# A change to a kernel

A Trainium2 kernel in raw Bass. Each change is traced through the code before it is run; then its result is given, and at the end why.

## The inputs

From the reference program:

~~~python
D_MODEL = 1024
BATCH = 1
SEQ = 512
DEPTH = 1
DEC_BATCH = 8
DEC_SEQ = 1
PAST_LEN = 2048
PAGE_SIZE = 128
HEAD_DIM = 64
MIX_WIDTH = D_MODEL
SGU_GROUPS = (MIX_WIDTH // 2) // HEAD_DIM
ATT_HEADS = (MIX_WIDTH // 2) // HEAD_DIM
SGU_WIDTH = SGU_GROUPS * HEAD_DIM
ATT_WIDTH = ATT_HEADS * HEAD_DIM
PROJ_COLS = 2 * SGU_WIDTH + 3 * ATT_WIDTH
CHUNK = 128
BLOCK = 128
DILATED_PATTERNS = ((128, 1), (512, 4), (2048, 16))
MAX_WINDOW = 2048
ROPE_THETA = 10000.0
N_EXPERT_GROUPS = 4
EXPERTS_PER_GROUP = 8
N_EXPERTS = N_EXPERT_GROUPS * EXPERTS_PER_GROUP
EXPERT_TOP_K = 2
D_EXPERT = 128
EPS = 1e-6
kernel_name = "hybrid_sgu_dilated_attn_hmoe_step"
_drawn_inputs = setup_inputs
def setup_inputs(seed: int = 0) -> dict:
    key = jax.random.key(seed)
    ks = jax.random.split(key, 20)
    f32 = jnp.float32
    nrm = lambda k, shape, scale: jax.random.normal(k, shape, f32) * scale
    buf = min(MAX_WINDOW, PAST_LEN)
    return {
        "x_prompt": nrm(ks[0], (BATCH, SEQ, D_MODEL), 1.0),
        "x_sample": nrm(ks[1], (DEC_BATCH, DEC_SEQ, D_MODEL), 1.0),
        "cache_win_k": nrm(ks[2], (DEPTH, DEC_BATCH, buf, ATT_HEADS, HEAD_DIM), 1.0),
        "cache_win_v": nrm(ks[3], (DEPTH, DEC_BATCH, buf, ATT_HEADS, HEAD_DIM), 1.0),
        "ln1_g": 1.0 + nrm(ks[4], (DEPTH, D_MODEL), 0.02),
        "w_in": nrm(ks[5], (DEPTH, D_MODEL, PROJ_COLS), D_MODEL ** -0.5),
        "sgu_norm_g": 1.0 + nrm(ks[6], (DEPTH, SGU_GROUPS, HEAD_DIM), 0.02),
        "sgu_w": nrm(ks[7], (DEPTH, SGU_GROUPS, CHUNK, CHUNK), CHUNK ** -0.5),
        "sgu_b": 1.0 + nrm(ks[8], (DEPTH, SGU_GROUPS, CHUNK), 0.02),
        "w_out": nrm(ks[9], (DEPTH, MIX_WIDTH, D_MODEL), MIX_WIDTH ** -0.5),
        "ln2_g": 1.0 + nrm(ks[10], (DEPTH, D_MODEL), 0.02),
        "w_router_group": nrm(ks[11], (DEPTH, D_MODEL, N_EXPERT_GROUPS), D_MODEL ** -0.5),
        "b_router_group": nrm(ks[12], (DEPTH, N_EXPERT_GROUPS), 0.01),
        "w_router_expert": nrm(ks[13], (DEPTH, D_MODEL, N_EXPERTS), D_MODEL ** -0.5),
        "b_router_expert": nrm(ks[14], (DEPTH, N_EXPERTS), 0.01),
        "w_gate": nrm(ks[15], (DEPTH, N_EXPERTS, D_MODEL, D_EXPERT), D_MODEL ** -0.5),
        "w_up": nrm(ks[16], (DEPTH, N_EXPERTS, D_MODEL, D_EXPERT), D_MODEL ** -0.5),
        "w_down": nrm(ks[17], (DEPTH, N_EXPERTS, D_EXPERT, D_MODEL), D_EXPERT ** -0.5),
        "lnf_g": 1.0 + nrm(ks[18], (D_MODEL,), 0.02),
    }
def setup_inputs(seed=0):
    import zlib
    import numpy as np
    out = dict(_drawn_inputs(seed))
    spreads = {}
    factors = {'sgu_norm_g': 2.786, 'ln2_g': 2.704, 'b_router_expert': 5.683, 'lnf_g': 2.908}
    for name, (base, spread) in spreads.items():
        noise = np.random.default_rng([zlib.crc32(name.encode()), seed]).standard_normal(out[name].shape)
        drawn = base * np.exp(spread * noise) if base else spread * noise
        out[name] = __import__('jax').numpy.asarray(drawn.astype(out[name].dtype))
    for name, factor in factors.items():
        out[name] = (out[name] * factor).astype(out[name].dtype)
    return out
~~~

## The kernel

This version passes the check below. Parts that the changes do not touch are left out, as marked.

~~~python
from contextlib import ExitStack
import numpy as np
import concourse.bass as bass
from concourse import mybir
F32 = mybir.dt.float32
I32 = mybir.dt.int32
F16 = mybir.dt.float16
ALU = mybir.AluOpType
ACT = mybir.ActivationFunctionType
AX = mybir.AxisListType.X
P = 128
D = 1024
KD = D // P
SEQ = 512
NS = 8
NT = SEQ // P + 1
HEADS, HD = 8, 64
W = HEADS * HD
PAST = 2048
DILATIONS = (1, 4, 16)
NPAT = len(DILATIONS)
NG, EPG = 4, 8
NE = NG * EPG
FE = 128
CAP = 64
# ... lines 26 to 31 stand in the diff
NEG = -1e30
H_UP, W_UP = 16.0, 64.0
UNDO = 1.0 / (H_UP * W_UP)
# ... lines 35 to 40 left out
C_ROPE = C_MASK + 4 * P
C_LTRI = C_ROPE + 2 * NT * HD
C_IOTA = C_LTRI + P
C_M100 = C_IOTA + TOTAL
C_ECODE = C_M100 + EPG
C_VAL = C_ECODE + NE
# ... lines 47 to 53 left out
def constants():
# ... lines 55 to 65 left out
    for t in range(NT):
        pos = (t * P + r if t < NT - 1 else np.full(P, PAST)).astype(np.float32)
        ang = (pos[:, None] * inv[None, :]).astype(np.float32).astype(np.float64)
        at = C_ROPE + t * HD
# ... lines 70 to 76 left out
    for k in range(2):
        for t in range(NT):
            at = C_VAL + 2 * (k * NT + t)
# ... lines 80 to 82 left out
    for part in range(2):
# ... lines 84 to 97 left out
GROUP_AT = {"u": 0, "va": W, "q": 2 * W, "k": 3 * W, "v": 4 * W}
W_ORDER = ["q", "k", "va", "v", "u"]
# ... lines 100 to 106 left out
TURN_BANK = [n % 2 for n in range(TURNS.index(("sgu", 0)))] + [1] * (NT - 1)
# ... lines 108 to 137 left out
def build(nc, x_prompt, x_sample, cache_k, cache_v, ln1_g, w_in, sgu_g, sgu_wt, sgu_w, sgu_bt, sgu_b,
# ... lines 139 to 141 left out
    q_dram = nc.dram_tensor("sample_q", (NS, W), F32, kind="Internal").ap()
    y2_dram = nc.dram_tensor("expert_rows", (2 * ROWS, D), F32, kind="Internal").ap()
    with ExitStack() as ctx:
        def sb(name, shape, dt=F32):
            return ctx.enter_context(nc.sbuf_tensor(name, shape, dt))
        def sem(name):
            return ctx.enter_context(nc.semaphore(name))
# ... lines 149 to 159 stand in the diff
        ltri = sb("ltri", [P, P])
        iota = sb("iota", [P, TOTAL])
        small = sb("small", [P, EPG + NE + 4 * NT + HEADS + NS + NS * HEADS + 1])
        sT = sb("sT", [P, NPAT, NS * HEADS])
        wr = sb("wr", [P, KD, NG + NE])
        rbias = sb("rbias", [P, NG + NE])
        negm = sb("negm", [P, 32])
        den = sb("den", [P, 32])
        stat = sb("stat", [P, 72])
        epsc = sb("epsc", [P, 1])
        flag = sb("flag", [P, 1], I32)
        def cut(base, at, *shape):
            n = int(np.prod(shape))
            v = base[:, at:at + n]
            if len(shape) == 2:
                return v.rearrange("p (a b) -> p a b", a=shape[0])
# ... lines 176 to 181 stand in the diff
        val = small[:, o:o + 4 * NT].rearrange("p (a v) -> p a v", v=2)
        o += 4 * NT
        hm2, bind2 = small[:, o:o + HEADS], small[:, o + HEADS:o + HEADS + NS]
# ... lines 185 to 187 left out
        qT = cut(big, 0, 4, SEQ)
        kT = cut(big, 2048, 4, SEQ)
        mask = cut(big, 4096, 512)
        qn = cut(big, 4608, 2, W)
        qs = cut(big, 5632, W)
        kn = cut(big, 6144, NT, W)
        vn = cut(big, 8704, NT, W)
# ... lines 195 to 198 left out
        diag = cut(big, 13312, NS * HEADS)[0:NS * HEADS]
        own = cut(big, 13376, NS * HEADS)[0:NS]
        vsplit = big[:, 13440:14976].bitcast(F16).rearrange("p (s a n) -> p s a n", s=2, a=NPAT)
        attT = big[:, 15872:17920].bitcast(F16).rearrange("p (a c n) -> p a c n", a=2, c=4)
        sqt = cut(big, 17920, W)
        hbuf = cut(big, 15872, 2, D)
        vv = cut(big, 18432, NT, W)
        uu = cut(big, 20992, NT, W)
        cos = cut(big, 23552, NT, HD)
        sin = cut(big, 23552 + NT * HD, NT, HD)
        bcol = cut(big, 24192, HEADS)
        w00 = cut(big, 24200, HEADS)[0:NS]
        b0 = cut(big, 24208, HEADS)[0:NS]
# ... lines 212 to 230 stand in the diff
        qb = cut(att, 3072, 2, 512)
        rtmp = cut(att, 0, W)
        vr = cut(vring, 0, 2, NPAT, W)
        h2n = cut(vring, 0, 2, D)
        wt = h2T
        gvb = gv[:, 0:W]
        sall = gv[0:NS * HEADS, 0:NPAT * P + 1]
        at = [0]
        def route(*shape):
            n = int(np.prod(shape))
            v = cut(att, at[0], *shape)
# ... lines 242 to 247 stand in the diff
        gpick = route(NT, NG)
        gidx = route(NT)
        lmul = route(NT, NE)
        sel = route(NT, EPG)
        sel2 = route(NT, EPG)
        pickt = route(NT, EPG)
        m12 = route(2, NT)
# ... lines 255 to 274 stand in the diff
        x_in = [sem(f"x_in{t}") for t in range(NT)]
        gain_in = sem("gain_in")
        ident_in, rope_in, mask_in, consts_in, gv_in, wt_in, wt_mask = [
            sem(n) for n in ("ident_in", "rope_in", "mask_in", "consts_in", "gv_in", "wt_in", "wt_masked")]
        w_loaded = [[sem(f"w_piece{i}_in_{place}") for i in range(PIECES)] for place in "ab"]
        kq_in = [sem(f"keys_and_q_in{i}") for i in range(2)]
        q_stored = sem("q_stored")
        v_in = [sem(f"v_in{i}") for i in range(2)]
        squares, h_ready = sem("squares"), sem("h_ready")
        tp_ready, tp_free_a, tp_free_d = sem("tp_ready"), sem("tp_free_scalar"), sem("tp_free_vector")
        turn_high, w_high, w_split, fin_high = sem("turn_high"), sem("w_high"), sem("w_split"), sem("fin_high")
        va_sum, va_root = sem("va_sum"), sem("va_root")
        acc_ready, free_d, free_a = sem("acc_ready"), sem("acc_free_vector"), sem("acc_free_scalar")
        q_ready, k_ready = sem("q_ready"), sem("k_ready")
        s_ready, masked_s, exp_done, p_scaled, p_turned, pt_copied, pv_done, att_high, att_low = [
            sem(n) for n in ("s_ready", "masked_s", "exp_done", "p_scaled", "p_turned", "pt_copied", "pv_done",
                             "att_high", "att_low")]
        ones_set, eps_set, rooted = sem("ones_set"), sem("eps_set"), sem("rooted")
        prods, sums = sem("prods"), sem("sums")
        self_s, st_ready, sall_ready, sexp, sp_ready, stb_ready, ptm_zeroed, ptm_ready, sample_pv, heads_masked, fin_ready, fin_copied, v_high, v_split = [
            sem(n) for n in ("self_s", "st_ready", "sall_ready", "sexp", "sp_ready", "stb_ready", "ptm_zeroed", "ptm_ready",
                             "sample_pv", "heads_masked", "fin_ready", "fin_copied", "v_high", "v_split")]
        va_ready, sgu_s_ready = sem("va_ready"), sem("sgu_s_ready")
        sq2, h2_ready, r_done = sem("sq2"), sem("h2_ready"), sem("router_done")
        h2w = [sem(f"h2_written{t}") for t in range(NT)]
        dv, dv_more = sem("vector_step"), sem("vector_step_more_rounds")
        gexp_in, gexp, eexp_in, eexp = sem("gexp_in"), sem("gexp"), sem("eexp_in"), sem("eexp")
# ... lines 302 to 316 stand in the diff
        xs = x_sample.rearrange("b a d -> (b a) d")
        w_in_v = w_in.rearrange("a (k p) n -> (a p) k n", p=P)
        w_out_v = w_out.rearrange("a (k p) n -> (a p) k n", p=P)
        gate_v = [w[0].rearrange("e (p k) f -> p e (k f)", k=KD) for w in (w_gate, w_up)]
        down_v = w_down[0].rearrange("e p n -> p e n")
# ... lines 322 to 327 left out
        def left(eng, unit):
            scalar, count = evacuated(UNIT[unit])
            eng.wait_ge(free_a if scalar else free_d, count)
# ... lines 331 to 341 stand in the diff
            sp.dma_start(x[:, 0, :], xp[0]).then_inc(x_in[0], 16)
            sp.dma_start(x[:, 1, :], xp[1]).then_inc(x_in[1], 16)
            def load_w(n):
                if n == 4:
                    sp.wait_ge(self_s, 1)
                    sp.wait_ge(tp_ready, TURN[("k", NT - 2)] + 1)
                    sp.wait_ge(out_k, 32)
                elif n >= 1:
                    sp.wait_ge(w_split, PIECES * n)
                if n < 5:
                    at = GROUP_AT[W_ORDER[n]]
                    src = w_in_v[:, :, at:at + W]
# ... lines 354 to 357 left out
            def load_k(b):
                if b >= 2:
                    sp.wait_ge(prods, b - 1)
# ... lines 361 to 383 left out
            sp.dma_start(iota[:, :], const[:, C_IOTA:C_IOTA + TOTAL]).then_inc(consts_in, 16)
# ... lines 385 to 411 left out
                load_v(b)
            sp.wait_ge(masked_s, len(TASKS))
            sp.wait_ge(s_ready, len(TASKS))
# ... lines 415 to 422 stand in the diff
            sp.wait_ge(tp_ready, TURN[("sgu", NT - 1)] + 1)
            sp.wait_ge(out_k, 32)
# ... lines 425 to 463 stand in the diff
                for k in range(2):
                    at = k * ROWS + t * P
                    sp.dma_start(rows[0:n, t, k], y2_dram[at:at + n, :]).then_inc(rows_in[t], 16)
            for i, t in enumerate(LAST_ORDER):
                sp.wait_ge(y_ready, i + 1)
                sp.dma_start(yp[t] if t < NT - 1 else ys, x[0:rows_of(t), t, :]).then_inc(y_out, 16)
            sp.wait_ge(y_out, 16 * NT)
        @block.gpsimd
        def _(pool):
# ... lines 473 to 476 left out
            for b in range(NS):
                if b == 3:
                    pool.wait_ge(k_ready, NT)
                    pool.dma_start(kp, kn[:, 0:4, :]).then_inc(out_k, 16)
                    pool.dma_start(k_sample.rearrange("a b t h d -> (a b t) (h d)"), kn[0:NS, 4, :]).then_inc(out_k, 16)
# ... lines 482 to 484 left out
                nc.gpsimd.tensor_tensor(
                    prod[:, :, :], kring[:, b % 2],
                    qb[:, b % 2, :].unsqueeze(1).to_broadcast([P, NPAT, W]), ALU.mult).then_inc(prods, 1)
            pool.wait_ge(prods, NS)
# ... lines 489 to 493 left out
            pool.dma_start(sgu_v_sample.rearrange("a b t h d -> (a b t) (h d)"), vn[0:NS, 4, :]).then_inc(out_s, 16)
            left(pool, ("v", NT - 1))
            pool.dma_start(vp, vv[:, 0:4, :]).then_inc(out_v, 16)
            pool.dma_start(v_sample.rearrange("a b t h d -> (a b t) (h d)"), vv[0:NS, 4, :]).then_inc(out_v, 16)
            for t in range(NT):
                pool.wait_ge(h2_ready, t + 1)
                pool.dma_start(h2_dram[t * P:t * P + rows_of(t), :], h2n[0:rows_of(t), t % 2, :]).then_inc(h2w[t], 16)
# ... lines 501 to 503 left out
            for t in range(NT):
                pool.wait_ge(h2w[t], 16)
            pool.wait_ge(tab_ready, 1)
            def gather(n, b, first=False):
                if not first:
                    pool.wait_ge(turned, n - 1)
                nc.gpsimd.tensor_copy(idxg[:, b:b + 1], tab[:, bass.ds(n, 1)]).then_inc(gidx_copied, 1)
                pool.wait_ge(gidx_copied, n + 1)
                nc.gpsimd.indirect_dma_start(
                    out=xg[:, b, :], out_offset=None, in_=h2_dram,
# ... lines 514 to 547 stand in the diff
        def _(act):
            act.dma_start(gain[:, :], ln1_g.partition_broadcast(P)).then_inc(gain_in, 16)
            act.dma_start(ident[:, :], const[:, C_IDENT:C_IDENT + P]).then_inc(ident_in, 16)
            def turn(unit, dst):
# ... lines 552 to 554 left out
                src = tp[TURN_BANK[n]][:, 0:4 * m].rearrange("p (c m) -> p c m", c=4)
                nc.scalar.activation(dst, src, ACT.Copy).then_inc(tp_free_a, 1)
            def turn_split(unit, dst):
# ... lines 558 to 561 left out
                nc.scalar.activation(dst, src, ACT.Copy, scale=H_UP).then_inc(turn_high, 1)
            def split_high(n, i):
# ... lines 564 to 566 left out
                nc.scalar.activation(wg[:, n % 2, 0, 2 * i:2 * i + 2, :], pieces(n)[i], ACT.Copy,
                                     scale=W_UP).then_inc(w_high, 1)
# ... lines 569 to 602 left out
            def copy_unit(unit, dst):
                n = UNIT[unit]
                act.wait_ge(acc_ready, n + 1)
                nc.scalar.activation(dst, acc[n % 2][0:dst.shape[0], 0:W], ACT.Copy, scale=UNDO).then_inc(free_a, 1)
# ... lines 607 to 609 left out
            def va(t):
# ... lines 611 to 616 left out
                nc.scalar.activation(sqt[0:rows], z, ACT.Square, scale=UNDO * HD ** -0.5).then_inc(free_a, 1)
# ... lines 618 to 631 left out
            def copy_pt(n):
# ... lines 633 to 636 left out
                nc.scalar.activation(pt_sb[:, n % 2, 0:width], ptb[:, 0:width], ACT.Copy).then_inc(pt_copied, 1)
            def high_v(b):
# ... lines 639 to 643 left out
                nc.scalar.activation(vsplit[:, 0], vr[:, b % 2], ACT.Copy, scale=V_UP).then_inc(v_high, 1)
            def high_att(t):
                act.wait_ge(pv_done, 4 * (t + 1))
                nc.scalar.activation(attT[:, 0, :, cols(t)], ovb[:, :].rearrange("p (c m) -> p c m", c=4), ACT.Copy,
                                     scale=H_UP).then_inc(att_high, 1)
# ... lines 649 to 674 left out
            nc.scalar.activation(hT[:, 0, 4:8, cols(NT - 1)], fin.rearrange("p (c b) -> p c b", c=4),
                                 ACT.Copy, scale=H_UP * UNDO_PV).then_inc(fin_high, 1)
# ... lines 677 to 681 left out
            def square2(t):
# ... lines 683 to 685 left out
                if t >= 2:
                    act.wait_ge(h2w[t - 2], 16)
# ... lines 688 to 691 left out
            def turn_h2(t):
                if t >= 1:
                    act.wait_ge(r_done, t)
                else:
                    act.wait_ge(acc_ready, UNIT[("mix", 3)] + 1)
                for c in range(2):
                    turn(("h2", 2 * t + c), h2T[:, 4 * c:4 * c + 4, 0:rows_of(t)])
            for t in range(NT):
                square2(t)
                turn_h2(t)
            act.wait_ge(gexp_in, 1)
# ... lines 703 to 769 stand in the diff
                nc.scalar.activation(hflat[0:n, 0:D], x[0:n, t, :], ACT.Square, scale=D ** -0.5,
                                     accum_out=stat[0:n, 24 + t:25 + t]).then_inc(sq3, 1)
                root(sq3, i + 1, stat[0:n, 24 + t:25 + t])
        @block.vector
        def _(dve):
# ... lines 775 to 780 left out
            def low(unit, dst):
# ... lines 782 to 785 left out
                V.scalar_tensor_tensor(out=dst[:, 1], in0=src, scalar=H_UP, in1=dst[:, 0],
                                       op0=ALU.mult, op1=ALU.subtract).then_inc(tp_free_d, 1)
# ... lines 788 to 792 left out
            def split_low(n, i):
                dve.wait_ge(w_high, PIECES * n + i + 1)
                V.scalar_tensor_tensor(out=wg[:, n % 2, 1, 2 * i:2 * i + 2, :], in0=pieces(n)[i], scalar=W_UP,
                                       in1=wg[:, n % 2, 0, 2 * i:2 * i + 2, :],
                                       op0=ALU.mult, op1=ALU.subtract).then_inc(w_split, 1)
# ... lines 798 to 804 left out
            def rope(kind, t):
# ... lines 806 to 811 left out
                half = HD // 2
# ... lines 813 to 819 left out
                V.tensor_tensor(t3[:, :, half:HD], z[:, :, 0:half], tb(sin, half, HD), ALU.mult).then_inc(free_d, 1)
# ... lines 821 to 823 left out
            def sum_prod(b):
                dve.wait_ge(prods, b + 1)
# ... lines 826 to 872 left out
            def low_att(t):
                dve.wait_ge(att_high, t + 1)
                V.scalar_tensor_tensor(out=attT[:, 1, :, cols(t)], in0=ovb[:, :].rearrange("p (c m) -> p c m", c=4),
                                       scalar=H_UP, in1=attT[:, 0, :, cols(t)],
                                       op0=ALU.mult, op1=ALU.subtract).then_inc(att_low, 1)
# ... lines 878 to 913 left out
            def sample_probs():
# ... lines 915 to 917 left out
                dve.wait_ge(prods, NS)
                V.tensor_scalar(diag, ident[0:R, 0:R], sall[:, NPAT * P:], None, ALU.mult).then_inc(sp_ready, 1)
            def sample_columns():
# ... lines 921 to 930 left out
                V.tensor_scalar(own, tp[1][0:NS, NPAT * R:(NPAT + 1) * R], P_UP * V_UP, None, ALU.mult).then_inc(ptm_ready, 1)
            def mix(j):
                u = UNIT[("mix", j)]
                dve.wait_ge(acc_ready, u + 1)
                for g in range(2):
                    cols_ = slice((2 * j + g) * HD, (2 * j + g + 1) * HD)
                    src = acc[u % 2][:, g * 256:(g + 1) * 256].rearrange("p (t n) -> p t n", t=4)
                    last = V.scalar_tensor_tensor(out=uu[:, 0:4, cols_], in0=src,
                                                  scalar=bcol[:, 2 * j + g:2 * j + g + 1], in1=uu[:, 0:4, cols_],
                                                  op0=ALU.add, op1=ALU.mult)
                last.then_inc(free_d, 1)
# ... lines 942 to 946 left out
            for n in range(len(TASKS)):
# ... lines 948 to 960 left out
                for b in VALUE_AFTER.get(n, []):
                    dve.wait_ge(v_high, b + 1)
                    V.scalar_tensor_tensor(out=vsplit[:, 1], in0=vr[:, b % 2], scalar=V_UP, in1=vsplit[:, 0],
                                           op0=ALU.mult, op1=ALU.subtract).then_inc(v_split, 1)
# ... lines 965 to 981 left out
            V.tensor_tensor(h8(masked), h8(tp[0][:, :]), g8(hm2), ALU.mult).then_inc(heads_masked, 1)
            low_att(NT - 2)
            dve.wait_ge(fin_high, 1)
            V.scalar_tensor_tensor(out=hT[:, 1, 4:8, cols(NT - 1)], in0=fin.rearrange("p (c b) -> p c b", c=4),
                                   scalar=H_UP * UNDO_PV, in1=hT[:, 0, 4:8, cols(NT - 1)],
                                   op0=ALU.mult, op1=ALU.subtract).then_inc(fin_copied, 1)
# ... lines 988 to 1019 left out
            dve.wait_ge(r_done, NT)
# ... lines 1021 to 1025 left out
            V.tensor_tensor(ge, L4, over_t(gmax, NG), ALU.subtract).then_inc(gexp_in, 1)
# ... lines 1027 to 1044 left out
            V.tensor_tensor(ex, m12[:, 1, :], m12[:, 0, :], ALU.subtract).then_inc(eexp_in, 1)
# ... lines 1046 to 1074 left out
            dve.wait_ge(h2w[NT - 1], 16)
            dve.wait_ge(h2w[NT - 2], 16)
            V.tensor_tensor(onehot_p, over_r(iota[:, 0:P], 2 * NT), over_t(r1, P), ALU.is_equal)
            def tables(part, a, b, bank, chain):
# ... lines 1079 to 1087 left out
                dve.wait_ge(tabs, part + 1)
                src = bank[:, 0:2 * m].rearrange("p (v n) -> p v n", v=2)
                tt = tabtmp[:, 0:2 * m].rearrange("p (v n) -> p v n", v=2)
                step(V.tensor_scalar(tt, src, 0.0, FAR, ALU.is_equal, ALU.mult), chain)
                dst = tab.rearrange("p (v n) -> p v n", v=2)[:, :, a:b]
                V.scalar_tensor_tensor(out=dst, in0=src, scalar=-1.0, in1=tt, op0=ALU.add, op1=ALU.add).then_inc(tab_ready, 1)
            tables(0, 0, PAIRS, tp[0], dv)
# ... lines 1095 to 1141 stand in the diff
                n = rows_of(t)
                xt = x[0:n, t, :]
                dve.wait_ge(rows_in[t], 32)
                step(V.scalar_tensor_tensor(out=xt, in0=rows[0:n, t, 0], scalar=gates[0:n, 0, t:t + 1], in1=xt,
                                            op0=ALU.mult, op1=ALU.add))
                V.scalar_tensor_tensor(out=xt, in0=rows[0:n, t, 1], scalar=gates[0:n, 1, t:t + 1], in1=xt,
# ... lines 1148 to 1162 left out
        def _(pe):
            T = nc.tensor
            def turns(unit, parts):
                n = TURN[unit]
                bank = TURN_BANK[n]
                if bank in TURN_BANK[:n]:
                    before = n - 1 - TURN_BANK[:n][::-1].index(bank)
                    wait_turned_out(pe, TURNS[before])
# ... lines 1171 to 1249 left out
            def turn_scores():
# ... lines 1251 to 1255 left out
                T.matmul(tp[0][0:R, 384:392], bindT, stat[0:NS, 32:40], start=True, stop=True).then_inc(st_ready, 1)
            def turn_probs():
# ... lines 1258 to 1260 left out
                T.matmul(tp[1][0:NS, NPAT * R:(NPAT + 1) * R], bind, diag, start=True, stop=True).then_inc(stb_ready, 1)
            def sample_values(b, p_):
# ... lines 1263 to 1267 left out
                first, last = b + p_ == 0, b == NS - 1 and p_ == NPAT - 1
# ... lines 1269 to 1318 left out
            def router(t):
# ... lines 1320 to 1324 left out
                ins.then_inc(r_done, 1)
# ... lines 1326 to 1329 left out
            def project_out(t, half):
# ... lines 1331 to 1333 left out
                pe.wait_ge(w_split, PIECES * (6 + half))
# ... lines 1335 to 1370 left out
            def table_sums(part, a, b):
                m = b - a
                pe.wait_ge(onehots, part + 1)
                for kt in range(2 * NT):
                    n = rows_of(kt % NT)
                    ins = T.matmul(tp[part][:, 0:2 * m], onehot_p[0:n, kt, :], val_q[part][0:n, kt, :, :],
                                   start=kt == 0, stop=kt == 2 * NT - 1)
                ins.then_inc(tabs, 1)
            for t in range(NT):
                ins = T.matmul(acc[1][:, 256:256 + NE], ones[:, :], M[:, t, :], start=t == 0, stop=t == NT - 1)
            ins.then_inc(cnt_ready, 1)
            wait_turned_out(pe, ("h2", 2 * NT - 1))
            table_sums(0, 0, PAIRS)
            def turn_x(n, b):
                pe.wait_ge(x_landed[b], gathered(n, b))
# ... lines 1386 to 1452 stand in the diff
    a = {k: np.asarray(v) for k, v in inputs.items()}
    sgu_w = a["sgu_w"][0]
    feeds = {
# ... lines 1456 to 1460 left out
        "sgu_bt": a["sgu_b"][0].T, "sgu_b0": a["sgu_b"][0, :, 0],
        "w_out": a["w_out"], "ln2_g": a["ln2_g"].reshape(-1),
        "w_router": np.concatenate([a["w_router_group"][0], a["w_router_expert"][0]], 1).reshape(P, KD, NG + NE),
# ... lines 1464 to 1482 left out
~~~

## The check

Each version is built for the chip and then run in the instruction-level simulator with its race detector on. The run must end, and the outputs must be finite and agree with the reference within bounds. A version can fail by a data race, a semaphore race, a deadlock, NaN or inf, wrong values, a read of memory that it has not written, or a refusal by the build. The simulator fills memory that was never written with NaN and refuses most reads of bytes that still belong to an earlier tile.

## Change 1, to the kernel above

~~~diff
--- before.py
+++ after.py
@@ -26,6 +26,7 @@
 PAIRS = NE // 2
 ROUNDS = -(-(SEQ + NS) // CAP)
 TOTAL = ROUNDS * PAIRS
+SLOTS = 6
 ROWS = SEQ + NS
 EPS = 1e-6
 SCALE = HD ** -0.5
@@ -149,11 +150,8 @@
         x = sb("x", [P, NT, D])
         hflat = sb("tokens_split", [P, KD * (SEQ + NS)])
         wflat = sb("weights_split", [P, 2 * KD * W])
-        att = sb("att", [P, 4096])
-        vring = sb("vring", [P, 3072])
-        h2T = sb("h2T", [P, KD, P])
+        mid = sb("middle", [P, 4096 + 3072 + KD * P + 512])
         gain = sb("gain", [P, D])
-        gv = sb("gv", [P, 512])
         big = sb("big", [P, 4 * 6144])
         ident = sb("ident", [P, P])
         ones = sb("ones", [P, P])
@@ -176,6 +174,8 @@
             if len(shape) == 3:
                 return v.rearrange("p (a b c) -> p a b c", a=shape[0], b=shape[1])
             return v
+        att, vring = mid[:, 0:4096], mid[:, 4096:7168]
+        h2T, gv = cut(mid, 7168, KD, P), mid[:, 8192:8704]
         m100 = small[:, 0:EPG]
         ecode = small[:, EPG:EPG + NE]
         o = EPG + NE
@@ -212,19 +212,16 @@
         ew = big[:, :].rearrange("p (s m e n) -> p s m e n", s=4, m=3, e=2)
         hT = hflat[:, :].bitcast(F16).rearrange("p (a k n) -> p a k n", a=2, k=KD)
         wg = wflat[:, :].bitcast(F16).rearrange("p (s a k n) -> p s a k n", s=2, a=2, k=KD)
-        pieces_a = [cut(vring, 1024 * i, 2, W) for i in range(3)] + [cut(h2T[:, :, :].rearrange("p k n -> p (k n)"), 0, 2, W)]
+        pieces_a = [cut(vring, 1024 * i, 2, W) for i in range(3)] + [cut(mid, 7168, 2, W)]
         pieces_b = [cut(big, 4608 + 1024 * i, 2, W) for i in range(PIECES)]
         def pieces(n):
             return pieces_a if n < 4 else pieces_b
         once = wflat[:, 0:6144].rearrange("p (m e n) -> p m e n", m=3, e=2)
-        places = [ew[:, slot] for slot in range(4)] + [once]
+        sixth = mid[:, 2048:8192].rearrange("p (m e n) -> p m e n", m=3, e=2)
+        places = [ew[:, slot] for slot in range(4)] + [once, sixth]
         yrow = cut(wflat, 6144, 2, D)
         xg = cut(hflat, 0, 2, D)
-        xsplit = hflat[:, 2048:4096].bitcast(F16).rearrange("p (b k a c) -> p b k a c", b=2, k=KD, a=2)
-        sg = cut(vring, 2048, 2, 2 * CAP)
-        hid = cut(vring, 2304, 2, 2 * CAP)
-        idxg = vring[:, 2560:2562].bitcast(I32)
-        idxs = vring[:, 2562:2564].bitcast(I32)
+        xT = cut(hflat, 2048, 2, KD, P)
         s_sb = cut(att, 0, 2, 512)
         p_sb = cut(att, 1024, 2, 512)
         pt_sb = cut(att, 2048, 2, 512)
@@ -242,6 +239,10 @@
             at[0] += n
             return v
         onehot_p = route(NT * P).bitcast(F16).rearrange("p (a b) -> p a b", a=2 * NT)
+        r4, gates, table = route(2 * NT), route(2, NT), route(2 * TOTAL)
+        sg, hid, hidT = route(2, FE), route(2, P), route(2, P)
+        idxg, idxs = route(2).bitcast(I32), route(2).bitcast(I32)
+        assert at[0] <= 2048
         L = route(NT, NG + NE)
         gmax, gsum, gp = route(NT), route(NT), route(NT)
         ge = route(NT, NG)
@@ -255,20 +256,16 @@
         i12 = route(2, NT)
         o12 = route(2 * NT, EPG)
         ex = route(NT)
-        gates = route(2, NT)
         O = route(2, NT, NE)
         M = route(NT, NE)
         X = route(NT, NE)
         OX = route(2 * NT, NE)
-        rk, rm, r1, r2, r3, r4, rk2, rk3 = [route(2 * NT) for _ in range(8)]
-        table = route(2 * TOTAL)
-        tabtmp = route(2 * PAIRS * (ROUNDS - 1))
-        assert at[0] <= 3072
-        esplit = [v.bitcast(F16).rearrange("p (a k f) -> p a k f", a=2, k=KD) for v in (
-            att[:, 3072:4096], h2T[:, :, :].rearrange("p k n -> p (k n)"), vring[:, 0:1024], vring[:, 1024:2048])]
+        rk, rm, r1, r2, r3, rk2, rk3 = [route(2 * NT) for _ in range(7)]
+        assert at[0] <= 4096
+        tabtmp = wflat[:, 7680:7680 + 2 * PAIRS * (ROUNDS - 1)]
         tab = table.bitcast(I32)
-        val_q = [cut(vring[:, 2564:3072].bitcast(F16), 0, 2 * NT, 2, PAIRS),
-                 cut(vring[:, :].bitcast(F16), 0, 2 * NT, 2, TOTAL - PAIRS)]
+        val_q = [cut(gv[:, :].bitcast(F16), 0, 2 * NT, 2, PAIRS),
+                 cut(wflat[:, 6144:7680].bitcast(F16), 0, 2 * NT, 2, TOTAL - PAIRS)]
         banks = [ctx.enter_context(nc.psum_tensor(f"bank{i}", [P, 512], F32)) for i in range(8)]
         acc, tp, sbk, ptb, ovb = banks[0:2], banks[2:4], banks[4:6], banks[6], banks[7]
         fin = ptb[:, 512 - 4 * NS:512]
@@ -302,15 +299,15 @@
         picks, ranks, onehots, tabs, tab_ready, flag_ready, cnt_ready = [
             sem(n) for n in ("picks", "ranks", "onehots", "tabs", "tab_ready", "flag_ready", "cnt_ready")]
         zeroed = sem("zeroed")
-        gu_in = [[sem(f"{m}_in{i}") for i in range(5)] for m in ("gate", "up")]
-        down_in = [sem(f"down_in{i}") for i in range(5)]
+        gu_in = [sem(f"gate_up_in{i}") for i in range(SLOTS)]
+        down_in = [sem(f"down_in{i}") for i in range(SLOTS)]
         gidx_copied, sidx_copied = sem("gidx_copied"), sem("sidx_copied")
         x_landed = [sem(f"x_landed{i}") for i in range(2)]
         y_landed = [sem(f"y_landed{i}") for i in range(2)]
-        e_high, e_split, x_high = sem("expert_high"), sem("expert_split"), sem("x_high")
-        turned, x_split, gu_parts, silu_done, hid_done, down_done, y_copied = [
-            sem(n) for n in ("turned", "x_split", "gate_up_parts", "silu_done", "hid_done", "down_done", "y_copied")]
-        rows_ready, out_k, out_v, out_s, y_out = sem("rows_ready"), sem("out_k"), sem("out_v"), sem("out_s"), sem("y_out")
+        turned, xt_a, xt_d, gu_done, silu_done, hid_done, hid_turned, hid_copied, down_done, y_a, y_d = [
+            sem(n) for n in ("turned", "x_copied_scalar", "x_copied_vector", "gate_up_done", "silu_done", "hid_done",
+                             "hid_turned", "hid_copied", "down_done", "y_copied_scalar", "y_copied_vector")]
+        out_k, out_v, out_s, y_out = sem("out_k"), sem("out_v"), sem("out_s"), sem("y_out")
         rows_in = [sem(f"rows_in{t}") for t in range(NT)]
         mixed, sq3, y_ready = sem("mixed"), sem("sq3"), sem("y_ready")
         xp = x_prompt.rearrange("a (t p) d -> (a t) p d", p=P)
@@ -331,11 +328,10 @@
         def wait_turned_out(eng, unit):
             split, count = turned_out(TURN[unit])
             eng.wait_ge(tp_free_d if split else tp_free_a, count)
-        def gate_up_loads(sp, slot, pair):
-            for m in range(2):
-                sp.dma_start(places[slot][:, m], gate_v[m][:, bass.ds(pair, 2), :]).then_inc(gu_in[m][slot], 16)
-        def down_load(sp, slot, pair):
-            sp.dma_start(places[slot][:, 2], down_v[:, bass.ds(pair, 2), :]).then_inc(down_in[slot], 16)
+        def gate_up_load(sp, j, m):
+            sp.dma_start(places[j % SLOTS][:, m], gate_v[m][:, 2 * j:2 * j + 2, :]).then_inc(gu_in[j % SLOTS], 16)
+        def down_load(sp, j):
+            sp.dma_start(places[j % SLOTS][:, 2], down_v[:, 2 * j:2 * j + 2, :]).then_inc(down_in[j % SLOTS], 16)
         block = ctx.enter_context(nc.Block())
         @block.sync
         def _(sp):
@@ -415,8 +411,11 @@
             sp.wait_ge(self_s, 1)
             sp.wait_ge(prods, NS)
             sp.wait_ge(w_split, 7 * PIECES)
-            gate_up_loads(sp, 0, 0)
-            down_load(sp, 0, 0)
+            def whole(j):
+                gate_up_load(sp, j, 0)
+                gate_up_load(sp, j, 1)
+                down_load(sp, j)
+            whole(0)
             sp.wait_ge(sums, NS)
             sp.wait_ge(acc_ready, UNIT[("mix", 3)] + 1)
             sp.wait_ge(sgu_s_ready, 1)
@@ -425,39 +424,39 @@
             sp.wait_ge(out_s, 16)
             sp.wait_ge(fin_ready, 1)
             sp.wait_ge(h2w[0], 16)
-            gate_up_loads(sp, 1, 2)
-            down_load(sp, 1, 2)
+            whole(1)
             sp.wait_ge(out_v, 32)
             sp.wait_ge(h2w[1], 16)
-            gate_up_loads(sp, 3, 6)
-            down_load(sp, 3, 6)
+            whole(3)
             sp.wait_ge(acc_ready, UNIT[("out", 2 * NT - 1)] + 1)
-            gate_up_loads(sp, 2, 4)
-            down_load(sp, 2, 4)
-            gate_up_loads(sp, 4, 8)
-            down_load(sp, 4, 8)
-            for n in range(5, PAIRS):
-                used = n - 4 if n < 9 else n - 3
-                before = (n - 2) % 4
-                if n > 5:
-                    sp.wait_ge(gu_in[1][before], weights(n - 1, before))
-                sp.wait_ge(e_split, 4 * used)
-                gate_up_loads(sp, (n - 1) % 4, 2 * n)
-                if n > 5:
-                    sp.wait_ge(down_in[before], weights(n - 1, before))
-                sp.wait_ge(down_done, used)
-                down_load(sp, (n - 1) % 4, 2 * n)
+            whole(2)
+            whole(4)
+            for t in range(NT):
+                sp.wait_ge(h2w[t], 16)
+            gate_up_load(sp, 5, 1)
+            sp.wait_ge(r_done, NT)
+            down_load(sp, 5)
+            sp.wait_ge(tab_ready, 1)
+            gate_up_load(sp, 5, 0)
+            def reload(base, j):
+                n, gone = base + j, last_use(j)
+                sp.wait_ge(gu_done, n - (gone - 1))
+                gate_up_load(sp, j, 0)
+                gate_up_load(sp, j, 1)
+                sp.wait_ge(down_done, n - (gone - 1))
+                down_load(sp, j)
+            for j in range(SLOTS, PAIRS):
+                reload(0, j)
             sp.wait_ge(flag_ready, 1)
             more = sp.value_load(flag[0:1, 0:1], min_val=0, max_val=1)
             with sp.If(more > 0):
-                with sp.Fori(PAIRS, TOTAL - PAIRS + 1, PAIRS) as r:
-                    with sp.Fori(0, PAIRS - 3, 4) as i:
-                        for j in range(4):
-                            sp.wait_ge(e_split, (r + i + (j - 3)) * 4)
-                            gate_up_loads(sp, (j + 3) % 4, i * 2 + 2 * j)
-                            sp.wait_ge(down_done, r + i + (j - 3))
-                            down_load(sp, (j + 3) % 4, i * 2 + 2 * j)
-            sp.wait_ge(rows_ready, 1)
+                with sp.Fori(PAIRS, TOTAL - PAIRS + 1, PAIRS) as base:
+                    for j in range(PAIRS):
+                        reload(base, j)
+                for b in range(2):
+                    sp.wait_ge(y_landed[b], 8 * TOTAL)
+            for b in range(2):
+                sp.wait_ge(y_landed[b], 8 * PAIRS)
             rows = big[:, 0:2 * NT * D].rearrange("p (t k n) -> p t k n", t=NT, k=2)
             for t in LAST_ORDER:
                 n = rows_of(t)
@@ -514,34 +513,32 @@
                     in_offset=bass.IndirectOffsetOnAxis(ap=idxg[:, b:b + 1], axis=0),
                     bounds_check=n + (ROWS - 1), oob_is_err=False).then_inc(x_landed[b], 16)
             def scatter(n, b):
-                pool.wait_ge(y_copied, n + 1)
                 nc.gpsimd.tensor_copy(idxs[:, b:b + 1], tab[:, bass.ds(n + TOTAL, 1)]).then_inc(sidx_copied, 1)
                 pool.wait_ge(sidx_copied, n + 1)
+                pool.wait_ge(y_a, n + 1)
+                pool.wait_ge(y_d, n + 1)
                 nc.gpsimd.indirect_dma_start(
                     out=y2_dram, out_offset=bass.IndirectOffsetOnAxis(ap=idxs[:, b:b + 1], axis=0),
                     in_=yrow[:, b, :], in_offset=None,
                     bounds_check=n + (2 * ROWS - 1), oob_is_err=False).then_inc(y_landed[b], 16)
-            def work(first, last):
-                gather(first, 0, first == 0)
-                gather(first + 1, 1, first == 0)
-                gather(first + 2, 0)
-                with pool.Fori(first, last - 7, 4) as i:
-                    for j in range(4):
-                        gather(i + (j + 3), (j + 1) % 2)
-                        scatter(i + j, j % 2)
-                for n in range(last - 4, last):
-                    if n + 3 < last:
-                        gather(n + 3, (n + 1) % 2)
-                    scatter(n, n % 2)
+            def work(base):
+                for j in range(4):
+                    gather(base + j, j % 2, isinstance(base, int) and j < 2)
+                for j in range(PAIRS):
+                    if j + 4 < PAIRS:
+                        gather(base + (j + 4), j % 2)
+                    if j >= 2 or not isinstance(base, int):
+                        pool.wait_ge(y_landed[j % 2], base * 8 + 16 * (j // 2))
+                    scatter(base + j, j % 2)
                 for b in range(2):
-                    pool.wait_ge(y_landed[b], 8 * last)
-            work(0, PAIRS)
+                    pool.wait_ge(y_landed[b], base * 8 + 8 * PAIRS)
+            work(0)
             pool.wait_ge(flag_ready, 1)
             more = pool.value_load(flag[0:1, 0:1], min_val=0, max_val=1)
             with pool.If(more > 0):
                 pool.wait_ge(tab_ready, 2)
-                work(PAIRS, TOTAL)
-            pool.drain().then_inc(rows_ready, 1)
+                with pool.Fori(PAIRS, TOTAL - PAIRS + 1, PAIRS) as base:
+                    work(base)
             for s_, n_ in ((out_k, 32), (out_v, 32), (out_s, 16)):
                 pool.wait_ge(s_, n_)
         @block.scalar
@@ -703,67 +700,39 @@
             nc.scalar.activation(ge, ge, ACT.Exp).then_inc(gexp, 1)
             act.wait_ge(eexp_in, 1)
             nc.scalar.activation(ex, ex, ACT.Exp).then_inc(eexp, 1)
-            def high_e(n, slot, q):
-                act.wait_ge(gu_in[q // 2][slot], weights(n, slot))
-                if not isinstance(n, int) or n > 0:
-                    act.wait_ge(gu_parts, n * 4 + (q - 3))
-                nc.scalar.activation(esplit[q][:, 0], places[slot][:, q // 2, q % 2, :].rearrange("p (k f) -> p k f", k=KD),
-                                     ACT.Copy, scale=W_UP).then_inc(e_high, 1)
-            act.wait_ge(prods, NS)
-            high_e(0, 0, 0)
-            act.wait_ge(r_done, NT)
-            high_e(0, 0, 1)
-            for t in range(NT):
-                act.wait_ge(h2w[t], 16)
-            high_e(0, 0, 2)
-            high_e(0, 0, 3)
             act.wait_ge(h2_ready, NT)
             act.dma_start(gain[:, :], lnf_g.partition_broadcast(P)).then_inc(gain_in, 16)
-            def high_x(n, b):
+            def copy_x(n, b):
                 act.wait_ge(turned, n + 1)
-                for c in range(2):
-                    last = nc.scalar.activation(xsplit[:, b, 4 * c:4 * c + 4, 0, :], sbk[c][:, :].rearrange("p (k c) -> p k c", k=4),
-                                                ACT.Copy, scale=H_UP)
-                last.then_inc(x_high, 1)
+                nc.scalar.activation(xT[:, b, 0:4, :], sbk[0][:, :].rearrange("p (k c) -> p k c", k=4),
+                                     ACT.Copy).then_inc(xt_a, 1)
             def silu(n, b):
-                act.wait_ge(gu_parts, n * 4 + 2)
-                nc.scalar.activation(sg[:, b], ptb[:, 0:2 * CAP], ACT.Silu, scale=UNDO).then_inc(silu_done, 1)
+                act.wait_ge(gu_done, n + 1)
+                nc.scalar.activation(sg[:, b], (ptb, ovb)[b][:, 0:FE], ACT.Silu).then_inc(silu_done, 1)
+            def copy_hidden(n, b):
+                act.wait_ge(hid_turned, n + 1)
+                nc.scalar.activation(hidT[:, b], (ptb, ovb)[b][:, 2 * FE:2 * FE + P], ACT.Copy).then_inc(hid_copied, 1)
             def copy_y(n, b, first=False):
                 act.wait_ge(down_done, n + 1)
                 if not first:
                     act.wait_ge(y_landed[b], scattered(n, b))
-                for half in range(2):
-                    last = nc.scalar.activation(yrow[:, b, half * 512:(half + 1) * 512], (acc, tp)[b][half][:, :], ACT.Copy)
-                last.then_inc(y_copied, 1)
-            def middle(n, b, slot, first=False):
-                high_e(n + 1, slot, 0)
-                silu(n, b)
-                high_x(n + 1, 1 - b)
-                high_e(n + 1, slot, 1)
-                copy_y(n, b, first)
-                high_e(n + 1, slot, 2)
-                high_e(n + 1, slot, 3)
-            def work(first, last):
-                if first > 0:
-                    act.wait_ge(tabs, 2)
-                    for q in range(4):
-                        high_e(first, (first - 1) % 4, q)
-                high_x(first, 0)
-                if first == 0:
-                    for n in range(4):
-                        middle(n, n % 2, n + 1, n < 2)
-                with act.Fori(4 if first == 0 else first, last - 7, 4) as i:
-                    for j in range(4):
-                        middle(i + j, j % 2, j)
-                for n in range(last - 4, last - 1):
-                    middle(n, n % 2, n % 4)
-                silu(last - 1, 1)
-                copy_y(last - 1, 1)
-            work(0, PAIRS)
+                nc.scalar.activation(yrow[:, b, 0:512], (acc, tp)[b][0][:, :], ACT.Copy).then_inc(y_a, 1)
+            def work(base):
+                copy_x(base, 0)
+                for j in range(PAIRS):
+                    silu(base + j, j % 2)
+                    if j + 1 < PAIRS:
+                        copy_x(base + (j + 1), (j + 1) % 2)
+                    if j >= 1:
+                        copy_y(base + (j - 1), (j - 1) % 2, isinstance(base, int) and j <= 2)
+                    copy_hidden(base + j, j % 2)
+                copy_y(base + (PAIRS - 1), 1)
+            work(0)
             act.wait_ge(flag_ready, 1)
             more = act.value_load(flag[0:1, 0:1], min_val=0, max_val=1)
             with act.If(more > 0):
-                work(PAIRS, TOTAL)
+                with act.Fori(PAIRS, TOTAL - PAIRS + 1, PAIRS) as base:
+                    work(base)
             for i, t in enumerate(LAST_ORDER):
                 n = rows_of(t)
                 act.wait_ge(mixed, i + 1)
@@ -1095,47 +1064,34 @@
             dve.wait_ge(cnt_ready, 1)
             step(V.tensor_reduce(rk[:, 0:1], acc[1][:, 256:256 + NE], AX, ALU.max))
             V.tensor_scalar(flag[:, :], rk[:, 0:1], float(CAP), None, ALU.is_gt).then_inc(flag_ready, 1)
-            def low_e(n, slot, q):
-                dve.wait_ge(e_high, n * 4 + (q + 1))
-                V.scalar_tensor_tensor(out=esplit[q][:, 1], in0=places[slot][:, q // 2, q % 2, :].rearrange("p (k f) -> p k f", k=KD),
-                                       scalar=W_UP, in1=esplit[q][:, 0], op0=ALU.mult, op1=ALU.subtract).then_inc(e_split, 1)
-            def low_x(n, b):
-                dve.wait_ge(x_high, n + 1)
-                for c in range(2):
-                    last = V.scalar_tensor_tensor(out=xsplit[:, b, 4 * c:4 * c + 4, 1, :],
-                                                  in0=sbk[c][:, :].rearrange("p (k c) -> p k c", k=4), scalar=H_UP,
-                                                  in1=xsplit[:, b, 4 * c:4 * c + 4, 0, :], op0=ALU.mult, op1=ALU.subtract)
-                last.then_inc(x_split, 1)
+            def copy_x(n, b):
+                dve.wait_ge(turned, n + 1)
+                V.tensor_copy(xT[:, b, 4:8, :], sbk[1][:, :].rearrange("p (k c) -> p k c", k=4)).then_inc(xt_d, 1)
             def hidden(n, b):
-                dve.wait_ge(gu_parts, n * 4 + 4)
                 dve.wait_ge(silu_done, n + 1)
-                V.scalar_tensor_tensor(out=hid[:, b], in0=ovb[:, 0:2 * CAP], scalar=UNDO, in1=sg[:, b],
-                                       op0=ALU.mult, op1=ALU.mult).then_inc(hid_done, 1)
-            def middle(n, b, slot):
-                low_e(n + 1, slot, 0)
-                hidden(n, b)
-                low_x(n + 1, 1 - b)
-                for q in range(1, 4):
-                    low_e(n + 1, slot, q)
-            def work(first, last):
-                for q in range(4):
-                    low_e(first, 0 if first == 0 else (first - 1) % 4, q)
-                low_x(first, 0)
-                if first == 0:
-                    for n in range(4):
-                        middle(n, n % 2, n + 1)
-                with dve.Fori(4 if first == 0 else first, last - 7, 4) as i:
-                    for j in range(4):
-                        middle(i + j, j % 2, j)
-                for n in range(last - 4, last - 1):
-                    middle(n, n % 2, n % 4)
-                hidden(last - 1, 1)
-            work(0, PAIRS)
+                V.tensor_tensor(hid[:, b], (ptb, ovb)[b][:, FE:2 * FE], sg[:, b], ALU.mult).then_inc(hid_done, 1)
+            def copy_y(n, b, first=False):
+                dve.wait_ge(down_done, n + 1)
+                if not first:
+                    dve.wait_ge(y_landed[b], scattered(n, b))
+                V.tensor_copy(yrow[:, b, 512:1024], (acc, tp)[b][1][:, :]).then_inc(y_d, 1)
+            def work(base):
+                copy_x(base, 0)
+                for j in range(PAIRS):
+                    hidden(base + j, j % 2)
+                    if j + 1 < PAIRS:
+                        copy_x(base + (j + 1), (j + 1) % 2)
+                    if j >= 1:
+                        copy_y(base + (j - 1), (j - 1) % 2, isinstance(base, int) and j <= 2)
+                copy_y(base + (PAIRS - 1), 1)
+            work(0)
             more = dve.value_load(flag[0:1, 0:1], min_val=0, max_val=1)
             with dve.If(more > 0):
-                dve.wait_ge(gu_parts, 4 * PAIRS)
+                for b in range(2):
+                    dve.wait_ge(y_landed[b], 8 * PAIRS)
                 tables(1, PAIRS, TOTAL, tp[1], dv_more)
-                work(PAIRS, TOTAL)
+                with dve.Fori(PAIRS, TOTAL - PAIRS + 1, PAIRS) as base:
+                    work(base)
             rows = big[:, 0:2 * NT * D].rearrange("p (t k n) -> p t k n", t=NT, k=2)
             dve.wait_ge(gain_in, 48)
             def add_rows(t):
@@ -1386,67 +1342,60 @@
                 for k in range(KD):
                     ins = T.transpose(sbk[k // 4][:, (k % 4) * P:(k % 4 + 1) * P], xg[:, b, k * P:(k + 1) * P], ident[:, :])
                 ins.then_inc(turned, 1)
-            def gate_up(n, b):
-                pe.wait_ge(x_split, n + 1)
-                for q in range(4):
-                    pe.wait_ge(e_split, n * 4 + (q + 1))
-                    e = q % 2
-                    for k in range(KD):
-                        for part, high_low in ((0, 0), (0, 1), (1, 0)):
-                            ins = T.matmul((ptb, ovb)[q // 2][:, e * CAP:(e + 1) * CAP], esplit[q][:, part, k, :],
-                                           xsplit[:, b, k, high_low, e * CAP:(e + 1) * CAP],
-                                           start=k + part + high_low == 0, stop=k == KD - 1 and part == 1)
-                    ins.then_inc(gu_parts, 1)
-            def down(n, j, b, first=False):
+            def gate_up(base, j):
+                n, b, slot = base + j, j % 2, j % SLOTS
+                pe.wait_ge(xt_a, n + 1)
+                pe.wait_ge(xt_d, n + 1)
+                pe.wait_ge(gu_in[slot], base * (2 * LOADS[slot]) + 32 * (j // SLOTS + 1))
+                for k in range(KD):
+                    for e in range(2):
+                        ins = T.matmul((ptb, ovb)[b][e * CAP:(e + 1) * CAP, 0:2 * FE], xT[:, b, k, e * CAP:(e + 1) * CAP],
+                                       places[slot][:, 0:2, e, k * FE:(k + 1) * FE], start=k == 0, stop=k == KD - 1)
+                ins.then_inc(gu_done, 1)
+            def turn_hidden(n, b):
                 pe.wait_ge(hid_done, n + 1)
-                pe.wait_ge(down_in[j], weights(n, j))
-                if not first:
-                    pe.wait_ge(y_copied, n - 1)
-                for e in range(2):
-                    for half in range(2):
-                        ins = T.matmul((acc, tp)[b][half][e * CAP:(e + 1) * CAP, :], hid[:, b, e * CAP:(e + 1) * CAP],
-                                       places[j][:, 2, e, half * 512:(half + 1) * 512], start=True, stop=True)
+                T.transpose((ptb, ovb)[b][:, 2 * FE:2 * FE + P], hid[:, b], ident[:, :]).then_inc(hid_turned, 1)
+            def down(base, j):
+                n, b, slot = base + j, j % 2, j % SLOTS
+                pe.wait_ge(hid_copied, n + 1)
+                pe.wait_ge(down_in[slot], base * LOADS[slot] + 16 * (j // SLOTS + 1))
+                if j >= 2 or not isinstance(base, int):
+                    pe.wait_ge(y_a, n - 1)
+                    pe.wait_ge(y_d, n - 1)
+                for half in range(2):
+                    for e in range(2):
+                        ins = T.matmul((acc, tp)[b][half][e * CAP:(e + 1) * CAP, :], hidT[:, b, e * CAP:(e + 1) * CAP],
+                                       places[slot][:, 2, e, half * 512:(half + 1) * 512], start=True, stop=True)
                 ins.then_inc(down_done, 1)
-            def work(first, last):
-                turn_x(first, 0)
-                start = first
-                if first == 0:
-                    start = 5
-                    for n in range(start):
-                        gate_up(n, n % 2)
-                        turn_x(n + 1, (n + 1) % 2)
-                        if n == 0:
-                            pe.wait_ge(flag_ready, 1)
-                            pe.wait_ge(tab_ready, 1)
-                        down(n, n, n % 2, n < 2)
-                rest = (last - start - 1) % 4 + 1
-                with pe.Fori(start, last - rest - 3, 4) as i:
-                    for j in range(4):
-                        slot, b = (start + j - 1) % 4, (start + j) % 2
-                        gate_up(i + j, b)
-                        turn_x(i + (j + 1), 1 - b)
-                        down(i + j, slot, b)
-                for n in range(last - rest, last):
-                    slot, b = (n - 1) % 4, n % 2
-                    gate_up(n, b)
-                    if n + 1 < last:
-                        turn_x(n + 1, 1 - b)
-                    down(n, slot, b)
-            work(0, PAIRS)
+            def work(base):
+                turn_x(base, 0)
+                for j in range(PAIRS):
+                    gate_up(base, j)
+                    if j + 1 < PAIRS:
+                        turn_x(base + (j + 1), (j + 1) % 2)
+                    if j >= 1:
+                        down(base, j - 1)
+                    if isinstance(base, int) and j == 0:
+                        pe.wait_ge(flag_ready, 1)
+                        pe.wait_ge(tab_ready, 1)
+                    turn_hidden(base + j, j % 2)
+                down(base, PAIRS - 1)
+            work(0)
             more = pe.value_load(flag[0:1, 0:1], min_val=0, max_val=1)
             with pe.If(more > 0):
-                pe.wait_ge(y_copied, PAIRS)
+                pe.wait_ge(y_a, PAIRS)
+                pe.wait_ge(y_d, PAIRS)
                 table_sums(1, PAIRS, TOTAL)
                 pe.wait_ge(tab_ready, 2)
-                work(PAIRS, TOTAL)
+                with pe.Fori(PAIRS, TOTAL - PAIRS + 1, PAIRS) as base:
+                    work(base)
 def scattered(n, b):
     return (n - b) * 8
 def gathered(n, b):
     return (n - b) * 8 + 16
-def weights(n, j):
-    if isinstance(n, int) and n < 5:
-        return 16
-    return (n - (j + 1)) * 4 + 16
+LOADS = [len(range(slot, PAIRS, SLOTS)) for slot in range(SLOTS)]
+def last_use(j):
+    return SLOTS if j >= SLOTS else j + PAIRS - range(j, PAIRS, SLOTS)[-1]
 def kernel(**inputs):
     import concourse.bacc as bacc
     from concourse.bass_utils import run_bass_kernel_spmd
~~~

### Trace

1. The diff, in order.
- `SLOTS = 6` is new. `att`, `vring`, `h2T` and `gv` become one tensor `mid` of 4096+3072+1024+512 = 8704 columns, the same total as before.
- The aliases are `att` 0:4096, `vring` 4096:7168, `h2T` 7168:8192 and `gv` 8192:8704.
- `sixth = mid[:, 2048:8192]` becomes the sixth weight place. `xT` replaces `xsplit`.
- The route area is reordered, with `r4, gates, table, sg, hid, hidT, idxg, idxs` put right after `onehot_p`. `tabtmp` and `val_q` move to `wflat` and `gv`.
- Semaphores: `gu_in` becomes one per slot, and the split semaphores give way to `xt_a`, `xt_d`, `hid_turned`, `hid_copied`, `y_a`, `y_d`.
- The SP loads are rewritten, with slot 5 loaded piecewise and then `reload`.
- Pool gathers run four ahead. ACT and DVE share the copies. PE uses x as stationary operand in fp32 and adds `turn_hidden`.
- `weights` is replaced by `LOADS` and `last_use`.

2. Slot arithmetic. `LOADS` for 16 pairs over 6 slots is [3,3,3,3,2,2]. `last_use(0)` = 0+16-12 = 4, and j=1..3 also give 4. `last_use(4)` = 4+16-10 = 10 and `last_use(5)` = 10, while j>=6 gives 6.
- `reload(0, 6)`: n=6, gone=6, wait `gu_done >= 1`, so pair 0 is finished with slot 0's gate and up.
- `reload(0, 15)` waits for 10, which is pair 9 in slot 3.
- `reload(16, 0)`: 16-3 = 13, which is pair 12 in slot 0.
All three are exact.

3. Wait values on weights. Pair 6 in slot 0 waits for 0+32*2 = 64, which is two loads of two DMAs. At base 16, j=0 waits for 16*6+32 = 128, against 3*32 from round one plus 32. For down, 16*3+16 = 64, which also matches. A reload is issued only after the previous load was fully awaited by PE, so two generations of increments do not mix.

4. Pool, first trips. `gather(0)` and `gather(1)` have no wait, `gather(2)` waits `turned >= 1`, and `gather(3)` waits for 2. At j=0, `gather(4)` waits for `turned >= 3`, which is `turn_x(2)`. PE reaches that after `gate_up(1)` and `down(0)`. `down(0)` needs `hid_copied` 1 and no scatter. Is there a cycle later? At j=4, `gather(8)` needs `turned` 7, after `down(4)`, which needs `y_a >= 3`, thus `copy_y(2)` and `scatter(0)`, already issued. No cycle forms. The last gather is at j=11, and j=12..15 only scatter.

5. Middle stages. `silu` reads `ptb` or `ovb` on ACT after `gu_done`. `hidden` reads the same bank on DVE only after `silu_done`. `T.transpose` into columns 256:384 waits for `hid_done`. `copy_hidden` reads after `hid_turned`, and PE's next write to that bank is `gate_up(j+2)`, after `down(j)` has waited `hid_copied`. The two engines therefore never meet in the bank.
The two expert groups write partitions 0:64 and 64:128, which are different quadrants. The Trainium skill's PSUM page says `first_mm` clears per bank and quadrant, so the interleaved groups do not clear one another. The moving operand is 2*128 = 256 columns, one bank, which is legal.

6. x copies. ACT reads `sbk[0]` and DVE reads `sbk[1]`, so the banks differ. `turn_x(n+1)` follows `gate_up(n)`, which waited for both `xt_a` and `xt_d` at n+1. `copy_x(n+2)` overwrites the `xT[b]` that `gate_up(n)` read, and `turned` n+3 lies after it on PE. This is ordered.

7. Output rows. ACT writes columns 0:512 and DVE 512:1024 of `yrow`. Both wait `y_landed[b] >= (n-b)*8`, which is 16 for n=2. The scatter waits for both `y_a` and `y_d`. Closed.

8. Slot 5 against its old tenants. In `mid`, gate is 2048:4096, up is 4096:6144 and down is 6144:8192. The up load is `gate_up_load(sp, 5, 1)`, after all `h2w[t]` but before `sp.wait_ge(r_done, NT)`. Columns 4096:6144 are `h2n`. Tile 3's turn precedes `square2(4)` in ACT's order. Tile 4's turn into `h2T` is ordered by neither `h2w[4]` nor an earlier wait. If PE's left-out source line reads `h2n`, nothing printed orders that read before the DMA. The source line is not printed, so this remains probable, not proved.

9. The gate load. It is `sp.wait_ge(tab_ready, 1)` then `gate_up_load(sp, 5, 0)`, writing columns 2048:4096. Which route tensors lie there, and are all finished at `tab_ready` 1? ROUNDS = ceil(520/64) = 9 and TOTAL = 144.
- `onehot_p` 640, `r4` 650, `gates` 660, `table` 948, `sg` 1204, `hid` 1460, `hidT` 1716, index pairs 1720. The first assert holds.
- `L` 1900, three of 5 to 1915, `ge` 1935, `gpick` 1955, `gidx` 1960, `lmul` 2120, `sel`, `sel2`, `pickt` 2240, `m12` 2250, `i12` 2260, `o12` 2340, `ex` 2345, `O` 2665, `M` 2825, `X` 2985, `OX` 3305.
- `rk` is therefore 3305:3315, and the last tensor ends at 3375, under 4096.
`M` is read by the count matmuls before `table_sums(0, ...)` on PE, and `tab_ready` follows `tabs`, so `M` is safe.

10. `rk` is used again. After `tables(0, 0, PAIRS, tp[0], dv)`, whose last instruction carries `.then_inc(tab_ready, 1)`, DVE runs `dve.wait_ge(cnt_ready, 1)`, then `step(V.tensor_reduce(rk[:, 0:1], acc[1][:, 256:256 + NE], AX, ALU.max))`, then `V.tensor_scalar(flag[:, :], rk[:, 0:1], ...).then_inc(flag_ready, 1)`. Column 3305 is inside the gate place of slot 5 (expert 1's half, 3072:4096).
SP's only condition is `tab_ready >= 1`, met before the reduce runs. SP waits for `flag_ready` only after all reloads. So the DMA write of column 3305 has no order with DVE's write and read there. In time the DMA usually lands later, since its fixed cost is about 2 µs, but no semaphore makes it so.

11. Could another wait order it? `cnt_ready` comes from PE and says nothing of DVE's reduce. PE waits for `flag_ready` before pair 0's down, but the slot 5 gate load is issued without PE. Before the change `rk` lay below column 3072 of `att` and the nearest weight piece began at 3072, so the overlap is new.

12. Other moved tenants. `r4` and `gates` sit below 2048, outside `sixth`, and survive for `add_rows` and the second tables. The second `tabtmp` and `val_q` lie in `wflat` 6144 onward, which is `yrow`, and DVE waits both `y_landed` at 128 before `tables(1, ...)`. That closes.

13. Forecast. Counts, banks and slots close. The certain fault is the unordered pair on `rk` at column 3305, present on every run whatever the routing, since the slot 5 load is unconditional. The `h2n` overlap of step 8 is a likely second fault of the same kind and would be met earlier. Values would probably be right in time order, so the race detector is what stops the version.

Verdict before the run: it fails with a data race (chance of passing: 9 in 100).

### Result

The version failed with a data race.

~~~text
RaceCondition: Single-core race (core 0)
WRITE(middle) without proper synchronization with prior op READ(middle) which is PE instruction #1258, but this WRITE is only synchronized with PE instructions through #1249. The current op is SDMA packets on HWDGE queue of SP (qSPDynamicHW) engines 0,1,2,3,4,5,6,7,8,9,10,11,12,13,14,15 (#118 on engine 0).
Prior Instruction I-4686 :  PE Matmult wait:S[tp_free_scalar]>=15 out=[dt.float32@bank3_set:[[512, 128], [1, 8]]] in=[dt.float32@ident_set:[[128, 8], [1, 8]], dt.float32@middle_set+4096:[[8704, 8], [1, 128]]] start_tensor_calc=True stop_tensor_calc=True is_transpose=True tile_size=(32, 128) tile_position=(0, 0) 
Current Instruction I-214 :  SP DMACopy wait:S[h2_written4]>=16 out=[dt.float32@middle_set+4096:[[8704, 128], [1024, 2], [1, 1024]]] in=[dt.float32@in_w_up_set+1310720:[[1024, 128], [131072, 2], [1, 1024]]] queue=qSPDynamicHW mode=Copy oob_is_err=True cce_op=AluOpType.bypass single_packet=False ant_dge_precooked=True  update:S[gate_up_in5]+=16
~~~

## Trying a fix

Step 8 found this: I-214, the slot 5 up load, waits only `h2_written4` while PE #1258 reads tile 4's `h2n` at column 4096. A wait for `r_done` must precede it. The gate load needs `flag_ready` for step 10's `rk`, the same slip.

~~~diff
--- before.py
+++ after.py
@@ -434,8 +434,8 @@
             for t in range(NT):
                 sp.wait_ge(h2w[t], 16)
+            sp.wait_ge(r_done, NT)
             gate_up_load(sp, 5, 1)
-            sp.wait_ge(r_done, NT)
             down_load(sp, 5)
-            sp.wait_ge(tab_ready, 1)
+            sp.wait_ge(flag_ready, 1)
             gate_up_load(sp, 5, 0)
             def reload(base, j):
~~~

The last router matmul follows tile 4's transposes on PE, so `r_done` at `NT` covers the reads of `h2n`. `flag_ready` follows both the tables and the last read of `rk` on DVE. Neither wait needs slot 5, so no cycle forms, and no count or size changes. What remains is a fault that the early stop hid, in the rewritten expert rounds or in left-out lines such as those of `tables`. Chance of passing: 77 in 100.

The patched version passed the check.

The pass confirms that no race on `middle` remains in the simulated order; the patched version was not run on a chip. The patch cures the fault and keeps slot 5. It gives up the overlap of the up load with the last router, and of the gate load with the count's reduce and flag. The `flag_ready` hunk was not tested alone, so the run does not prove that it was needed. That `r_done` at `NT` follows tile 4's transposes rests on the router's left-out lines, which need the turned rows in `h2T`; the pass agrees with it.

## Why change 1 failed

The rule comes from the message and the code: a DMA write must be ordered after every other engine's reads of its place. Pool's store and PE's transposes both read `h2n`, and `h2w[t]` proves that the store has read tile t's rows, but not that PE has.

Before the change the expert weight places lay in `big` and `wflat`, so no expert weight load landed on `h2n`. The Trainium skill's architecture overview says engines synchronize only through semaphores, so on a chip late transposes could read weights. That harm was not run and depends on timing.

The trace in hindsight. The forecast of a data race was right. Step 8 found the reported pair, but left it open on an unprinted line. The message settles that PE reads there. Step 13 ranked `rk` first, though it said the `h2n` overlap "would be met earlier".

Step 4 is false in "after `gate_up(1)` and `down(0)`": `turn_x(2)` runs before `down(0)`. It is also false in "after `down(4)`": `turned` 7 is `turn_x(6)`, which precedes `down(4)` and follows `down(3)`.

The second fault, `rk` at column 3305 under the slot 5 gate load, recounts correctly and was not run alone. The patched version lacks it, since `sp.wait_ge(flag_ready, 1)` now precedes that load.

To carry over. When a DMA load is given a place over a buffer that others have read or written, here Pool's store and PE's transposes, check that its waits cover each of those accesses, directly or through a chain of waits. A store's completion semaphore covers the store and what was ordered before it, and not another engine's read that nothing orders before the store.
